# A change to a kernel

A Trainium2 kernel in Tile. Each change is traced through the code before it is run; then its result is given, and at the end why.

## The inputs

From the reference program:

~~~python
D_MODEL = 1024
BATCH = 1
SEQ = 256
DEPTH = 2
D_CONV = D_MODEL
CONV_WIDTH = 3
RET_HEADS = 4
RET_QK_DIM = 128
RET_V_DIM = 256
RET_QK = RET_HEADS * RET_QK_DIM
RET_V = RET_HEADS * RET_V_DIM
CHUNK = 128
ROPE_BASE = 10000.0
D_FF = 4 * D_MODEL
EPS = 1e-6
MAX_START = 1024
IN_SIZES = (D_CONV, D_CONV, D_CONV, RET_QK, RET_QK, RET_V, RET_V, D_MODEL, D_MODEL)
D_IN = 3 * D_CONV + 2 * RET_QK + 2 * RET_V + 2 * D_MODEL
kernel_name = "hybrid_conv_retention_gated_block"
_drawn_inputs = setup_inputs
def setup_inputs(seed: int = 0) -> dict:
    key = jax.random.key(seed)
    ks = jax.random.split(key, 14)
    f32 = jnp.float32
    def dense(k, fan_in, fan_out):
        return jax.random.normal(k, (DEPTH, fan_in, fan_out), f32) * (fan_in ** -0.5)
    def gain(k, shape):
        return 1.0 + 0.02 * jax.random.normal(k, shape, f32)
    x = jax.random.normal(ks[0], (BATCH, SEQ, D_MODEL), f32)
    start = jax.random.randint(ks[1], (BATCH, 1), 0, MAX_START, dtype=jnp.int32)
    positions = (start + jnp.arange(SEQ, dtype=jnp.int32)[None, :]).astype(jnp.int32)
    return {
        "x": x,
        "positions": positions,
        "norm_mix": gain(ks[2], (DEPTH, D_MODEL)),
        "w_in": dense(ks[3], D_MODEL, D_IN),
        "conv_w": jax.random.normal(ks[4], (DEPTH, CONV_WIDTH, D_CONV), f32) * (CONV_WIDTH ** -0.5),
        "w_conv_out": dense(ks[5], D_CONV, D_MODEL),
        "ret_norm": gain(ks[6], (DEPTH, RET_V)),
        "w_ret_out": dense(ks[7], RET_V, D_MODEL),
        "w_o": dense(ks[8], D_MODEL, D_MODEL),
        "norm_mlp": gain(ks[9], (DEPTH, D_MODEL)),
        "w_up": dense(ks[10], D_MODEL, D_FF),
        "w_down": dense(ks[11], D_FF, D_MODEL),
        "norm_final": gain(ks[12], (D_MODEL,)),
    }
def setup_inputs(seed=0):
    import zlib
    import numpy as np
    out = dict(_drawn_inputs(seed))
    spreads = {}
    factors = {'ret_norm': 6.841, 'norm_final': 8.36, 'norm_mlp': 3.237}
    for name, (base, spread) in spreads.items():
        noise = np.random.default_rng([zlib.crc32(name.encode()), seed]).standard_normal(out[name].shape)
        drawn = base * np.exp(spread * noise) if base else spread * noise
        out[name] = __import__('jax').numpy.asarray(drawn.astype(out[name].dtype))
    for name, factor in factors.items():
        out[name] = (out[name] * factor).astype(out[name].dtype)
    return out
~~~

## The kernel

This version passes the check below.

~~~python
import math
from contextlib import ExitStack
import numpy as np
import concourse.bass as bass
import concourse.tile as tile
from concourse import mybir
from concourse._compat import with_exitstack
from concourse.masks import make_identity
F32 = mybir.dt.float32
F32R = mybir.dt.float32r
BF16 = mybir.dt.bfloat16
I32 = mybir.dt.int32
AF = mybir.ActivationFunctionType
ALU = mybir.AluOpType
P = 128
D = 1024
T = 256
KT = D // P
DEPTH = 2
HEADS = 4
DFF = 4096
EPS = 1e-6
NPAIR = 4
BLK = KT * 2 * P
FIRST = (1, 1, 2, 4)
WARM = 8
Q0, K0, V0, G0, GA0, GB0 = 3072, 3584, 4096, 5120, 6144, 7168
IN_ORDER = (
    [("q", Q0), ("q", Q0 + 256), ("k", K0), ("k", K0 + 256)]
    + [("v", V0 + 256 * i) for i in range(4)]
    + [("g", G0 + 256 * i) for i in range(4)]
    + [(n, o + 256 * i) for i in range(4) for n, o in (("cc", 1024), ("cu", 2048), ("cb", 0))]
    + [("ga", GA0 + 256 * i) for i in range(4)]
    + [("gb", GB0 + 256 * i) for i in range(4)]
)
BLOCKS_PER_LAYER = 32 + 4 * 3 + 16 + 16
G_MIX, G_MLP, G_RET, W_CONV, PER_LAYER = 0, 8, 16, 24, 48
@with_exitstack
def trunk_kernel(ctx, tc, xT, pos, w, par, cst, mask, out):
    nc = tc.nc
    PS = bass.MemoryType.PSUM
    const = ctx.enter_context(tc.tile_pool(name="const", bufs=1))
    raw_p = ctx.enter_context(tc.tile_pool(name="raw", bufs=3))
    hi_p = ctx.enter_context(tc.tile_pool(name="whi", bufs=3))
    lo_p = ctx.enter_context(tc.tile_pool(name="wlo", bufs=3))
    s8 = ctx.enter_context(tc.tile_pool(name="s8", bufs=11))
    tmp = ctx.enter_context(tc.tile_pool(name="tmp", bufs=8))
    small = ctx.enter_context(tc.tile_pool(name="small", bufs=4))
    sums = ctx.enter_context(tc.tile_pool(name="sums", bufs=1))
    bc = ctx.enter_context(tc.tile_pool(name="bc", bufs=1))
    ps_main = ctx.enter_context(tc.tile_pool(name="ps_main", bufs=5, space=PS))
    ps_misc = ctx.enter_context(tc.tile_pool(name="ps_misc", bufs=3, space=PS))
    n_par = par.shape[1]
    x = const.tile([P, KT, T], F32, name="x")
    ident = const.tile([P, P], F32, name="ident")
    ones = const.tile([P, P], F32, name="ones")
    idle = const.tile([P, 2 * T], BF16, name="idle")
    par_sb = const.tile([P, n_par], F32, name="par_sb")
    cst_sb = const.tile([P, 2], F32, name="cst_sb")
    mask_sb = const.tile([P, HEADS, T], F32, name="mask_sb")
    cos_t = const.tile([P, T], F32, name="cos_t")
    sin_t = const.tile([P, T], F32, name="sin_t")
    def stile(name, dt=F32):
        return s8.tile([P, KT, T], dt, tag="s8", name=name)
    def t2(name, dt=F32):
        return tmp.tile([P, 2, T], dt, tag="tmp", name=name)
    def split_block(raw, hi, lo, s):
        nc.scalar.copy(hi[:, s], raw[:, s])
        nc.vector.tensor_tensor(out=lo[:, s], in0=raw[:, s], in1=hi[:, s].bitcast(F32), op=ALU.subtract)
    def block_tiles():
        raw = raw_p.tile([P, BLK], F32, tag="raw", name="raw")
        whi = hi_p.tile([P, BLK], F32R, tag="whi", name="whi")
        wlo = lo_p.tile([P, BLK], F32R, tag="wlo", name="wlo")
        return raw, whi, wlo
    def load_block(i):
        raw, whi, wlo = block_tiles()
        nc.sync.dma_start(out=raw, in_=w[i])
        for p in range(2):
            split_block(raw, whi, wlo, slice(p * BLK // 2, (p + 1) * BLK // 2))
        return whi, wlo
    cnt = [0]
    ready = []
    def next_block(width=2 * P):
        i = cnt[0]
        cnt[0] += 1
        parts = ready.pop() if ready else load_block(i)
        return tuple(t.rearrange("p (k n) -> p k n", n=width) for t in parts)
    waiting = []
    def later(n, fn, *args):
        waiting.append([cnt[0] + n, fn, args])
    def run_waiting(everything=False):
        while True:
            due = [e for e in waiting if everything or e[0] <= cnt[0]]
            if not due:
                return
            waiting.remove(due[0])
            due[0][1](*due[0][2])
    def three(o, a, b, s, e, skip=True):
        (ah, al), (bh, bl) = a, b
        nc.tensor.matmul(o, lhsT=ah, rhs=bh, start=s, stop=False, skip_group_check=skip)
        nc.tensor.matmul(o, lhsT=ah, rhs=bl, start=False, stop=False, skip_group_check=skip)
        nc.tensor.matmul(o, lhsT=al, rhs=bh, start=False, stop=e, skip_group_check=skip)
    def proj(act, n_blocks=1):
        ps = ps_main.tile([P, 2, T], F32, tag="mm", name="ps")
        for b in range(n_blocks):
            whi, wlo = next_block()
            ahi, alo = act[b]
            for k in range(KT):
                for j in range(2):
                    c = slice(j * P, (j + 1) * P)
                    three(
                        ps[:, j, :], (whi[:, k, c], wlo[:, k, c]), (ahi[:, k, :], alo[:, k, :]),
                        b == 0 and k == 0 and j == 0, b == n_blocks - 1 and k == KT - 1,
                    )
            run_waiting()
        return ps
    def proj_one(act, n_blocks=2):
        ps = ps_main.tile([P, T], F32, tag="mm", name="ps1")
        n = 2 * KT
        for b in range(n_blocks):
            whi, wlo = next_block(P)
            for k in range(n):
                ahi, alo = act[(b * n + k) // KT]
                three(
                    ps, (whi[:, k, :], wlo[:, k, :]), (ahi[:, k % KT, :], alo[:, k % KT, :]),
                    b == 0 and k == 0, b == n_blocks - 1 and k == n - 1,
                )
            run_waiting()
        return ps
    def proj_tokens(act):
        ps = ps_main.tile([P, 2, T], F32, tag="mm", name="ps")
        whi, wlo = next_block()
        ahi, alo = act
        for k in range(KT):
            for j in range(2):
                c = slice(j * P, (j + 1) * P)
                (o, s, e) = (ps[:, j, :], k == 0 and j == 0, k == KT - 1)
                nc.tensor.matmul(o, lhsT=ahi[:, k, c], rhs=whi[:, k, :], start=s, stop=False, skip_group_check=True)
                nc.tensor.matmul(o, lhsT=ahi[:, k, c], rhs=wlo[:, k, :], start=False, stop=False, skip_group_check=True)
                nc.tensor.matmul(o, lhsT=alo[:, k, c], rhs=whi[:, k, :], start=False, stop=e, skip_group_check=True)
        run_waiting()
        return ps
    def split(src, hi, lo):
        nc.scalar.copy(hi, src)
        nc.vector.tensor_tensor(out=lo, in0=src, in1=hi.bitcast(F32), op=ALU.subtract)
    def rsqrt(y, v, scale, alloc):
        m, a = alloc("rs_m"), alloc("rs_a")
        yi = y.bitcast(I32)
        nc.vector.tensor_scalar(out=m, in0=v, scalar1=scale, scalar2=EPS, op0=ALU.mult, op1=ALU.add)
        nc.vector.tensor_scalar(
            out=yi, in0=m.bitcast(I32), scalar1=-0.5, scalar2=float(0x5F3759DF), op0=ALU.mult, op1=ALU.add
        )
        for _ in range(3):
            nc.vector.tensor_tensor(out=a, in0=y, in1=y, op=ALU.mult)
            nc.vector.scalar_tensor_tensor(out=a, in0=a, scalar=-0.5, in1=m, op0=ALU.mult, op1=ALU.mult)
            nc.vector.scalar_tensor_tensor(out=y, in0=a, scalar=1.5, in1=y, op0=ALU.add, op1=ALU.mult)
    def column_sums(o, src):
        nc.tensor.matmul(o, lhsT=ones, rhs=src, start=True, stop=True)
    class Norm:
        def __init__(self, gain, name):
            self.gain, self.name = gain, name
            self.sum = sums.tile([P, 2, T], F32, tag="sum", name=f"{name}_sum")
            if gain is not None:
                self.hi = stile(f"{name}_hi", F32R)
                self.lo = stile(f"{name}_lo", F32R)
        def split(self, k):
            g = self.gain[:, k:k + 1]
            nc.scalar.activation(self.hi[:, k, :], x[:, k, :], AF.Copy, scale=g)
            nc.vector.scalar_tensor_tensor(
                out=self.lo[:, k, :], in0=x[:, k, :], scalar=g, in1=self.hi[:, k, :].bitcast(F32),
                op0=ALU.mult, op1=ALU.subtract,
            )
        def square(self, p):
            s = slice(2 * p, 2 * p + 2)
            if p == 0:
                nc.scalar.activation(self.sum, x[:, s, :], AF.Square)
            else:
                sq = t2("sq")
                nc.scalar.activation(sq, x[:, s, :], AF.Square)
                nc.gpsimd.tensor_tensor(out=self.sum, in0=self.sum, in1=sq, op=ALU.add)
        def pair(self, p):
            for k in (2 * p, 2 * p + 1):
                self.split(k)
            self.square(p)
        def total(self):
            nc.gpsimd.tensor_tensor(
                out=self.sum[:, 0, :], in0=self.sum[:, 0, :], in1=self.sum[:, 1, :], op=ALU.add
            )
            st = ps_misc.tile([P, T], F32, tag="misc", name=f"{self.name}_st")
            column_sums(st, self.sum[:, 0, :])
            return st
    def gains(layer, at, n=KT):
        o = layer * PER_LAYER + at
        return par_sb[:, o:o + n]
    def both(t):
        return t.unsqueeze(1).broadcast_to([t.shape[0], 2, T])
    nc.vector.memset(idle, 0.0)
    nc.scalar.dma_start(out=par_sb, in_=par)
    norm = Norm(gains(0, G_MIX), "mix0")
    first = block_tiles()
    k0 = 0
    for n in FIRST:
        s = slice(k0 * 2 * P, (k0 + n) * 2 * P)
        nc.sync.dma_start(out=x[:, k0:k0 + n, :], in_=xT[:, k0:k0 + n, :])
        nc.sync.dma_start(out=first[0][:, s], in_=w[0, :, s])
        k0 += n
    for k in range(KT):
        norm.split(k)
        split_block(*first, slice(k * 2 * P, (k + 1) * 2 * P))
    ready.append(first[1:])
    warm = ps_misc.tile([P, 2 * T], F32, tag="misc", name="warm")
    for _ in range(WARM):
        nc.tensor.matmul(warm, lhsT=idle[:, :P], rhs=idle, start=True, stop=True)
    nc.gpsimd.dma_start(out=cst_sb, in_=cst)
    pos_i = const.tile([P, T], I32, name="pos_i")
    nc.gpsimd.dma_start(out=pos_i, in_=pos.broadcast_to([P, T]))
    nc.gpsimd.dma_start(out=mask_sb, in_=mask)
    make_identity(nc, ident)
    nc.gpsimd.memset(ones, 1.0)
    def rotation_tables():
        ang, n_, r, u, v = (tmp.tile([P, T], F32, tag="tmp", name=nm) for nm in ("ang", "turns", "red", "sh", "ch"))
        nc.vector.tensor_copy(ang, pos_i)
        nc.vector.tensor_scalar(out=ang, in0=ang, scalar1=cst_sb[:, 0:1], scalar2=None, op0=ALU.mult)
        big = 12582912.0
        nc.vector.tensor_scalar(
            out=n_, in0=ang, scalar1=1.0 / (2 * math.pi), scalar2=big, op0=ALU.mult, op1=ALU.add
        )
        nc.vector.tensor_scalar(out=n_, in0=n_, scalar1=big, scalar2=None, op0=ALU.subtract)
        c1, c2 = 6.0, 0.28125
        c3 = float(np.float32(round((2 * math.pi - c1 - c2) * 2.0 ** 17) / 2.0 ** 17))
        c4 = float(np.float32(2 * math.pi - c1 - c2 - c3))
        src = ang
        for c in (c1, c2, c3, c4):
            nc.vector.scalar_tensor_tensor(out=r, in0=n_, scalar=-c, in1=src, op0=ALU.mult, op1=ALU.add)
            src = r
        nc.scalar.activation(u, r, AF.Sin, scale=0.5)
        nc.vector.tensor_scalar(out=r, in0=r, scalar1=-1.0, scalar2=None, op0=ALU.mult)
        nc.vector.scalar_tensor_tensor(out=n_, in0=r, scalar=-1.0, in1=r, op0=ALU.mult, op1=ALU.max)
        nc.vector.tensor_scalar(
            out=n_, in0=n_, scalar1=-0.5, scalar2=math.pi / 2, op0=ALU.mult, op1=ALU.add
        )
        nc.scalar.activation(v, n_, AF.Sin)
        nc.vector.tensor_tensor(out=sin_t, in0=u, in1=v, op=ALU.mult)
        nc.vector.tensor_scalar(
            out=sin_t, in0=sin_t, scalar1=cst_sb[:, 1:2], scalar2=None, op0=ALU.mult
        )
        nc.vector.tensor_tensor(out=cos_t, in0=u, in1=u, op=ALU.mult)
        nc.vector.tensor_scalar(out=cos_t, in0=cos_t, scalar1=-2.0, scalar2=1.0, op0=ALU.mult, op1=ALU.add)
    for layer in range(DEPTH):
        act = [(norm.hi, norm.lo)]
        rr, rr2, cosq, sinq, cosk, sink = (
            bc.tile([P, T], F32, tag=n, name=n) for n in ("rr", "rr2", "cosq", "sinq", "cosk", "sink")
        )
        def factors(norm=norm):
            rsqrt(rr, norm.total(), 1.0 / D, lambda n: tmp.tile([P, T], F32, tag="tmp", name=n))
            nc.vector.tensor_tensor(out=rr2, in0=rr, in1=rr, op=ALU.mult)
            nc.vector.tensor_tensor(out=cosq, in0=cos_t, in1=rr, op=ALU.mult)
            nc.vector.tensor_tensor(out=sinq, in0=sin_t, in1=rr, op=ALU.mult)
            nc.gpsimd.tensor_tensor(out=cosk, in0=cos_t, in1=rr2, op=ALU.mult)
            nc.gpsimd.tensor_tensor(out=sink, in0=sin_t, in1=rr2, op=ALU.mult)
        if layer == 0:
            def begin():
                for p in range(NPAIR):
                    norm.square(p)
                rotation_tables()
                factors()
            later(1, begin)
        else:
            later(1, factors)
        qk = stile("qk")
        vt = s8.tile([P, 2, HEADS, T], F32, tag="s8", name="vt")
        sg = stile("sg")
        ta = tb = None
        yc_hi, yc_lo = stile("yc_hi", F32R), stile("yc_lo", F32R)
        yr_hi = yr_lo = None
        sc = None
        seen = {}
        def rotate(p, ps, cosr, sinr):
            d = qk[:, 2 * p:2 * p + 2, :]
            nc.vector.tensor_tensor(out=d, in0=ps, in1=both(cosr), op=ALU.mult)
            w_ = t2("rot")
            nc.vector.tensor_tensor(out=w_[0:64], in0=ps[64:128], in1=both(sinr[64:128, :]), op=ALU.mult)
            nc.vector.tensor_tensor(out=w_[64:128], in0=ps[0:64], in1=both(sinr[0:64, :]), op=ALU.mult)
            nc.gpsimd.tensor_tensor(out=d, in0=d, in1=w_, op=ALU.add)
        def value(h, ps):
            mu = small.tile([P, 2], F32, tag="mu", name="mu")
            nc.vector.tensor_reduce(out=mu, in_=ps, axis=mybir.AxisListType.X, op=ALU.add)
            nc.vector.tensor_scalar(out=mu, in0=mu, scalar1=1.0 / T, scalar2=None, op0=ALU.mult)
            for c in range(2):
                nc.vector.tensor_scalar(
                    out=vt[:, c, h, :], in0=ps[:, c, :], scalar1=mu[:, c:c + 1], scalar2=None, op0=ALU.subtract
                )
        def gate(p, ps):
            gr, th = t2("gr"), t2("th")
            nc.vector.tensor_tensor(out=gr, in0=ps, in1=both(rr), op=ALU.mult)
            nc.scalar.activation(th, gr, AF.Tanh, scale=0.5)
            nc.vector.scalar_tensor_tensor(
                out=sg[:, 2 * p:2 * p + 2, :], in0=th, scalar=1.0, in1=gr, op0=ALU.add, op1=ALU.mult
            )
        def merge_gate(dst, p, ps):
            d = dst[:, 2 * p:2 * p + 2, :]
            nc.vector.tensor_tensor(out=d, in0=ps, in1=both(rr), op=ALU.mult)
            nc.scalar.activation(d, d, AF.Tanh, scale=0.5)
        def conv_in(p, ps_u, z):
            nc.vector.tensor_tensor(out=z, in0=ps_u, in1=z, op=ALU.mult)
            acc = t2("acc")
            for j in range(2):
                k = 2 * p + j
                w0, w1, w2 = (gains(layer, W_CONV + KT * i + k, 1) for i in range(3))
                nc.scalar.activation(acc[:, j, :], z[:, j, :], AF.Copy, scale=w2)
                nc.vector.scalar_tensor_tensor(
                    out=acc[:, j, 1:], in0=z[:, j, :T - 1], scalar=w1, in1=acc[:, j, 1:], op0=ALU.mult, op1=ALU.add
                )
                nc.vector.scalar_tensor_tensor(
                    out=acc[:, j, 2:], in0=z[:, j, :T - 2], scalar=w0, in1=acc[:, j, 2:], op0=ALU.mult, op1=ALU.add
                )
            nc.gpsimd.tensor_tensor(out=acc, in0=acc, in1=both(rr), op=ALU.mult)
            return acc
        def conv_out(p, ps_b, acc):
            y = t2("y")
            nc.vector.tensor_tensor(out=y, in0=ps_b, in1=acc, op=ALU.mult)
            s = slice(2 * p, 2 * p + 2)
            split(y, yc_hi[:, s, :], yc_lo[:, s, :])
        def scores(h):
            ps = ps_misc.tile([P, T + P], F32, tag="misc", name="sc_ps")
            q, k = qk[:, h, :], qk[:, HEADS + h, :]
            nc.tensor.matmul(ps[:, :T], lhsT=k[:, :P], rhs=q, start=True, stop=True)
            nc.tensor.matmul(ps[:, T:], lhsT=k[:, P:], rhs=q[:, P:], start=True, stop=True)
            nc.vector.tensor_tensor(out=sc[:, h, :T], in0=ps[:, :T], in1=mask_sb[:, h, :], op=ALU.mult)
            nc.vector.tensor_tensor(out=sc[:, h, T:], in0=ps[:, T:], in1=mask_sb[:, h, :P], op=ALU.mult)
        def mix_values(h):
            ps = ps_misc.tile([P, 2, T], F32, tag="misc", name="o_ps")
            for j in range(2):
                c = slice(j * P, (j + 1) * P)
                nc.tensor.matmul(
                    ps[:, j, :], lhsT=vt[:, 0, h, c], rhs=sc[:, h, :T], start=True, stop=False, skip_group_check=True
                )
                nc.tensor.matmul(
                    ps[:, j, P:], lhsT=vt[:, 1, h, c], rhs=sc[:, h, T:], start=False, stop=True, skip_group_check=True
                )
            sq = t2("osq")
            nc.scalar.activation(sq, ps, AF.Square)
            s = slice(2 * h, 2 * h + 2)
            nc.vector.tensor_tensor(out=sg[:, s, :], in0=ps, in1=sg[:, s, :], op=ALU.mult)
            nc.gpsimd.tensor_tensor(out=osq[:, h, :], in0=sq[:, 0, :], in1=sq[:, 1, :], op=ALU.add)
        def head_out(i):
            st = ps_misc.tile([P, 2, T], F32, tag="misc", name="var_ps")
            column_sums(st, osq[:, 2 * i:2 * i + 2, :])
            rs = t2("rs")
            rsqrt(rs, st, 1.0 / T, t2)
            for h in range(2 * i, 2 * i + 2):
                y = t2("yr")
                for j in range(2):
                    nc.vector.scalar_tensor_tensor(
                        out=y[:, j, :], in0=sg[:, 2 * h + j, :], scalar=hg[:, 2 * h + j:2 * h + j + 1],
                        in1=rs[:, h - 2 * i, :], op0=ALU.mult, op1=ALU.mult,
                    )
                s = slice(2 * h, 2 * h + 2)
                split(y, yr_hi[:, s, :], yr_lo[:, s, :])
        hg = small.tile([P, KT], F32, tag="hg", name="hg")
        nc.gpsimd.tensor_scalar(out=hg, in0=gains(layer, G_RET), scalar1=0.5, scalar2=None, op0=ALU.mult)
        z = acc = None
        for name, _ in IN_ORDER:
            n = seen[name] = seen.get(name, -1) + 1
            if name == "v":
                value(n, proj_tokens(act[0]))
                continue
            if name == "cc" and n == 0:
                sc = s8.tile([P, HEADS, T + P], F32, tag="s8", name="sc")
                for h in range(HEADS):
                    later(1 + h, scores, h)
            elif name == "cu" and n == 1:
                osq = s8.tile([P, HEADS, T], F32, tag="osq", bufs=1, name="osq")
                for h in range(HEADS):
                    later(1 + h, mix_values, h)
            elif name == "cc" and n == 3:
                yr_hi, yr_lo = stile("yr_hi", F32R), stile("yr_lo", F32R)
                later(1, head_out, 0)
                later(2, head_out, 1)
            ps = proj(act)
            if name == "q":
                rotate(n, ps, cosq, sinq)
            elif name == "k":
                rotate(n + 2, ps, cosk, sink)
            elif name == "g":
                gate(n, ps)
            elif name == "cc":
                z = t2("z")
                nc.vector.tensor_tensor(out=z, in0=ps, in1=both(rr2), op=ALU.mult)
            elif name == "cu":
                acc = conv_in(n, ps, z)
            elif name == "cb":
                conv_out(n, ps, acc)
            elif name == "ga":
                ta = stile("ta") if n == 0 else ta
                merge_gate(ta, n, ps)
            elif name == "gb":
                tb = stile("tb") if n == 0 else tb
                merge_gate(tb, n, ps)
        for p in range(NPAIR):
            s = slice(2 * p, 2 * p + 2)
            ps = proj([(yc_hi, yc_lo)])
            nc.vector.scalar_tensor_tensor(
                out=ta[:, s, :], in0=ta[:, s, :], scalar=1.0, in1=ps, op0=ALU.add, op1=ALU.mult
            )
        mg_hi, mg_lo = stile("mg_hi", F32R), stile("mg_lo", F32R)
        for p in range(NPAIR):
            s = slice(2 * p, 2 * p + 2)
            ps = proj([(yr_hi, yr_lo)])
            nc.vector.scalar_tensor_tensor(
                out=tb[:, s, :], in0=tb[:, s, :], scalar=1.0, in1=ps, op0=ALU.add, op1=ALU.mult
            )
            m = t2("m")
            nc.vector.tensor_tensor(out=m, in0=ta[:, s, :], in1=tb[:, s, :], op=ALU.add)
            split(m, mg_hi[:, s, :], mg_lo[:, s, :])
        norm = Norm(gains(layer, G_MLP), f"mlp{layer}")
        for p in range(NPAIR):
            s = slice(2 * p, 2 * p + 2)
            ps = proj([(mg_hi, mg_lo)])
            nc.vector.scalar_tensor_tensor(
                out=x[:, s, :], in0=ps, scalar=0.5, in1=x[:, s, :], op0=ALU.mult, op1=ALU.add
            )
            norm.pair(p)
        rr2 = bc.tile([P, T], F32, tag="rr2", name="rr2m")
        def mlp_factor(norm=norm, rr2=rr2):
            st = norm.total()
            nc.vector.tensor_scalar(out=rr2, in0=st, scalar1=1.0 / D, scalar2=EPS, op0=ALU.mult, op1=ALU.add)
            nc.vector.reciprocal(rr2, rr2)
        later(1, mlp_factor)
        ups = []
        for p in range(DFF // 256):
            if p % 4 == 0:
                ups.append((stile("u_hi", F32R), stile("u_lo", F32R)))
            s = slice(2 * (p % 4), 2 * (p % 4) + 2)
            ps = proj([(norm.hi, norm.lo)])
            rl = t2("rl")
            nc.scalar.activation(rl, ps, AF.Relu)
            u = t2("u")
            nc.gpsimd.tensor_tensor(out=u, in0=rl, in1=rl, op=ALU.mult)
            split(u, ups[-1][0][:, s, :], ups[-1][1][:, s, :])
        last = layer == DEPTH - 1
        norm = Norm(None if last else gains(layer + 1, G_MIX), f"mix{layer + 1}")
        for p in range(NPAIR - last):
            s = slice(2 * p, 2 * p + 2)
            ps = proj(ups, 4)
            d = t2("d")
            nc.vector.tensor_tensor(out=d, in0=ps, in1=both(rr2), op=ALU.mult)
            nc.vector.tensor_tensor(out=x[:, s, :], in0=x[:, s, :], in1=d, op=ALU.add)
            norm.pair(p) if not last else norm.square(p)
    gf = par_sb[:, DEPTH * PER_LAYER:DEPTH * PER_LAYER + KT]
    o = stile("o")
    st = ps_misc.tile([P, 2], F32, tag="misc", name="st")
    def sums_of(sq, start, stop):
        for c in range(2):
            nc.tensor.matmul(
                st[:, c:c + 1], lhsT=sq[:, c * P:(c + 1) * P], rhs=ones[:, 0:1],
                start=start and c == 0, stop=stop, skip_group_check=True,
            )
    def weigh(k):
        nc.scalar.activation(o[:, k, :], x[:, k, :], AF.Copy, scale=gf[:, k:k + 1])
    for k in range(KT - 2):
        weigh(k)
    nc.gpsimd.tensor_tensor(out=norm.sum[:, 0, :], in0=norm.sum[:, 0, :], in1=norm.sum[:, 1, :], op=ALU.add)
    later(2, sums_of, norm.sum[:, 0, :], True, False)
    for k in (KT - 2, KT - 1):
        ps = proj_one(ups)
        d, sq = (tmp.tile([P, T], F32, tag="tmp", name=n) for n in ("d1", "sq1"))
        nc.vector.tensor_tensor(out=d, in0=ps, in1=rr2, op=ALU.mult)
        nc.vector.tensor_tensor(out=x[:, k, :], in0=x[:, k, :], in1=d, op=ALU.add)
        nc.scalar.activation(sq, x[:, k, :], AF.Square)
        weigh(k)
        if k == KT - 2:
            later(1, sums_of, sq, False, False)
        else:
            sums_of(sq, False, True)
    r = small.tile([P, 2], F32, tag="r", name="r")
    rsqrt(r, st, 1.0 / D, lambda n: small.tile([P, 2], F32, tag=n, name=n))
    rb = ps_misc.tile([P, T], F32, tag="misc", name="rb")
    for c in range(2):
        nc.tensor.matmul(
            rb[:, c * P:(c + 1) * P], lhsT=r[:, c:c + 1].broadcast_to([P, P]), rhs=ident, start=True, stop=True
        )
    rs = tmp.tile([P, T], F32, tag="tmp", name="rs1")
    nc.scalar.copy(rs, rb)
    for k0, n, mul, store in (
        (0, 1, nc.gpsimd, nc.gpsimd), (2, 2, nc.vector, nc.sync), (1, 1, nc.gpsimd, nc.gpsimd),
        (4, 2, nc.vector, nc.scalar), (6, 2, nc.vector, nc.sync),
    ):
        s = slice(k0, k0 + n)
        src = rs if mul is nc.gpsimd else rb
        mul.tensor_tensor(out=o[:, s, :], in0=o[:, s, :], in1=src.unsqueeze(1).broadcast_to([P, n, T]), op=ALU.mult)
        store.dma_start(out=out[:, s, :], in_=o[:, s, :])
def _feature_tiles(a):
    a = a.reshape(a.shape[:-1] + (KT, P))
    return np.moveaxis(a, -1, 0)
def _blocks(w, starts, width=256):
    out = []
    for r in range(0, w.shape[0], D):
        out.append(
            np.stack([w[r:r + D, c:c + width].reshape(KT, P, width).transpose(1, 0, 2).reshape(P, -1) for c in starts])
        )
    return out
def _constants():
    half = P // 2
    freq = (10000.0 ** (-np.arange(half, dtype=np.float64) / half)).astype(np.float32)
    cst = np.empty((P, 2), np.float32)
    cst[:, 0] = np.concatenate([freq, freq])
    cst[:half, 1], cst[half:, 1] = 2.0, -2.0
    lg = np.log1p(-np.exp2(-5.0 - np.arange(HEADS, dtype=np.float64)))
    rel = np.arange(T)[None, :] - np.arange(P)[:, None]
    m = np.where(rel[:, None, :] >= 0, np.exp(lg[None, :, None] * np.maximum(rel, 0)[:, None, :]), 0.0)
    return cst, (m * P ** -0.5).astype(np.float32)
def kernel(x, positions, norm_mix, w_in, conv_w, w_conv_out, ret_norm, w_ret_out, w_o, norm_mlp, w_up, w_down, norm_final):
    import concourse.bacc as bacc
    from concourse.bass_utils import run_bass_kernel_spmd
    f = lambda a: np.asarray(a)
    x, positions = f(x), f(positions)
    xT = np.ascontiguousarray(x[0].T.reshape(KT, P, T).transpose(1, 0, 2))
    blocks = []
    quarter = [256 * i for i in range(NPAIR)]
    for l in range(DEPTH):
        blocks += _blocks(f(w_in)[l], [c for _, c in IN_ORDER])
        for m in (w_conv_out, w_ret_out, w_o):
            blocks += _blocks(f(m)[l], quarter)
        blocks += _blocks(f(w_up)[l], [256 * i for i in range(DFF // 256)])
        down = np.stack(_blocks(f(w_down)[l], quarter)).transpose(1, 0, 2, 3)
        if l == DEPTH - 1:
            down, tail = down[:NPAIR - 1], down[NPAIR - 1].reshape(2, 2, P, KT, 2, P)
            blocks.append(down.reshape(-1, P, BLK))
            blocks.append(tail.transpose(4, 0, 2, 1, 3, 5).reshape(-1, P, BLK))
        else:
            blocks.append(down.reshape(-1, P, BLK))
    w = np.concatenate(blocks)
    par = []
    for l in range(DEPTH):
        par += [_feature_tiles(f(a)[l]) for a in (norm_mix, norm_mlp, ret_norm)]
        par.append(_feature_tiles(f(conv_w)[l]).reshape(P, -1))
    par.append(_feature_tiles(f(norm_final)))
    cst, mask = _constants()
    arrays = {
        "xT": xT, "pos": positions.reshape(1, T), "w": w, "par": np.ascontiguousarray(np.concatenate(par, axis=1)),
        "cst": cst, "mask": mask,
    }
    nc = bacc.Bacc("TRN2", target_bir_lowering=False, num_devices=1)
    args = [
        nc.dram_tensor(n, a.shape, mybir.dt.from_np(a.dtype), kind="ExternalInput").ap() for n, a in arrays.items()
    ]
    args.append(nc.dram_tensor("out", (P, KT, T), F32, kind="ExternalOutput").ap())
    with tile.TileContext(nc) as tc:
        trunk_kernel(tc, *args)
    r = run_bass_kernel_spmd(nc, [arrays], core_ids=[0])
    o = r.results[0]["out"]
    return np.ascontiguousarray(o.transpose(1, 0, 2).reshape(D, T).T).reshape(1, T, D)
~~~

## The check

Each version is built for the chip and then run in the instruction-level simulator with its race detector on. The run must end, and the outputs must be finite and agree with the reference within bounds. A version can fail by a data race, a semaphore race, a deadlock, NaN or inf, wrong values, a read of memory that it has not written, or a refusal by the build. The simulator fills memory that was never written with NaN and refuses most reads of bytes that still belong to an earlier tile. Tile gives a tile its slot at its first write; tiles of one tag take their slots in the order in which the code first writes them, while other ready work may be reordered; a deadlock over slots is found when the kernel is built.

## Change 1, to the kernel above

~~~diff
--- before.py
+++ after.py
@@ -22,8 +22,8 @@
 EPS = 1e-6
 NPAIR = 4
 BLK = KT * 2 * P
-FIRST = (1, 1, 2, 4)
-WARM = 8
+FIRST = ((1, 1, 2, 4), (2, 2, 4))
+WARM = 9
 Q0, K0, V0, G0, GA0, GB0 = 3072, 3584, 4096, 5120, 6144, 7168
 IN_ORDER = (
     [("q", Q0), ("q", Q0 + 256), ("k", K0), ("k", K0 + 256)]
@@ -53,7 +53,10 @@
     n_par = par.shape[1]
     x = const.tile([P, KT, T], F32, name="x")
     ident = const.tile([P, P], F32, name="ident")
-    ones = const.tile([P, P], F32, name="ones")
+    eps = const.tile([P, 1], F32, name="eps")
+    eps2 = const.tile([P, 1], F32, name="eps2")
+    ones = const.tile([P, P], F32R, name="ones")
+    ones_f = const.tile([P, P], F32, name="ones_f")
     idle = const.tile([P, 2 * T], BF16, name="idle")
     par_sb = const.tile([P, n_par], F32, name="par_sb")
     cst_sb = const.tile([P, 2], F32, name="cst_sb")
@@ -143,6 +146,10 @@
     def split(src, hi, lo):
         nc.scalar.copy(hi, src)
         nc.vector.tensor_tensor(out=lo, in0=src, in1=hi.bitcast(F32), op=ALU.subtract)
+    def newton(y, a, m):
+        nc.vector.tensor_tensor(out=a, in0=y, in1=y, op=ALU.mult)
+        nc.vector.scalar_tensor_tensor(out=a, in0=a, scalar=-0.5, in1=m, op0=ALU.mult, op1=ALU.mult)
+        nc.vector.scalar_tensor_tensor(out=y, in0=a, scalar=1.5, in1=y, op0=ALU.add, op1=ALU.mult)
     def rsqrt(y, v, scale, alloc):
         m, a = alloc("rs_m"), alloc("rs_a")
         yi = y.bitcast(I32)
@@ -151,11 +158,12 @@
             out=yi, in0=m.bitcast(I32), scalar1=-0.5, scalar2=float(0x5F3759DF), op0=ALU.mult, op1=ALU.add
         )
         for _ in range(3):
-            nc.vector.tensor_tensor(out=a, in0=y, in1=y, op=ALU.mult)
-            nc.vector.scalar_tensor_tensor(out=a, in0=a, scalar=-0.5, in1=m, op0=ALU.mult, op1=ALU.mult)
-            nc.vector.scalar_tensor_tensor(out=y, in0=a, scalar=1.5, in1=y, op0=ALU.add, op1=ALU.mult)
+            newton(y, a, m)
     def column_sums(o, src):
-        nc.tensor.matmul(o, lhsT=ones, rhs=src, start=True, stop=True)
+        hi, lo = (tmp.tile(list(src.shape), F32R, tag="tmp", name=n) for n in ("sum_hi", "sum_lo"))
+        split(src, hi, lo)
+        nc.tensor.matmul(o, lhsT=ones, rhs=hi, start=True, stop=False)
+        nc.tensor.matmul(o, lhsT=ones, rhs=lo, start=False, stop=True)
     class Norm:
         def __init__(self, gain, name):
             self.gain, self.name = gain, name
@@ -195,28 +203,38 @@
     def both(t):
         return t.unsqueeze(1).broadcast_to([t.shape[0], 2, T])
     nc.vector.memset(idle, 0.0)
+    nc.vector.memset(eps, EPS)
+    nc.scalar.activation(eps2, eps, AF.Square)
     nc.scalar.dma_start(out=par_sb, in_=par)
     norm = Norm(gains(0, G_MIX), "mix0")
-    first = block_tiles()
+    begun = [block_tiles() for _ in FIRST]
     k0 = 0
-    for n in FIRST:
+    for n in FIRST[0]:
         s = slice(k0 * 2 * P, (k0 + n) * 2 * P)
         nc.sync.dma_start(out=x[:, k0:k0 + n, :], in_=xT[:, k0:k0 + n, :])
-        nc.sync.dma_start(out=first[0][:, s], in_=w[0, :, s])
+        nc.sync.dma_start(out=begun[0][0][:, s], in_=w[0, :, s])
+        k0 += n
+    k0 = 0
+    for n in FIRST[1]:
+        s = slice(k0 * 2 * P, (k0 + n) * 2 * P)
+        nc.sync.dma_start(out=begun[1][0][:, s], in_=w[1, :, s])
         k0 += n
     for k in range(KT):
         norm.split(k)
-        split_block(*first, slice(k * 2 * P, (k + 1) * 2 * P))
-    ready.append(first[1:])
+        split_block(*begun[0], slice(k * 2 * P, (k + 1) * 2 * P))
+    for k in range(0, KT, 2):
+        split_block(*begun[1], slice(k * 2 * P, (k + 2) * 2 * P))
+    ready.extend(b[1:] for b in reversed(begun))
     warm = ps_misc.tile([P, 2 * T], F32, tag="misc", name="warm")
     for _ in range(WARM):
         nc.tensor.matmul(warm, lhsT=idle[:, :P], rhs=idle, start=True, stop=True)
-    nc.gpsimd.dma_start(out=cst_sb, in_=cst)
+    make_identity(nc, ident)
+    nc.gpsimd.memset(ones_f, 1.0)
+    nc.gpsimd.tensor_copy(ones, ones_f)
     pos_i = const.tile([P, T], I32, name="pos_i")
-    nc.gpsimd.dma_start(out=pos_i, in_=pos.broadcast_to([P, T]))
-    nc.gpsimd.dma_start(out=mask_sb, in_=mask)
-    make_identity(nc, ident)
-    nc.gpsimd.memset(ones, 1.0)
+    def late_loads():
+        nc.sync.dma_start(out=cst_sb, in_=cst)
+        nc.sync.dma_start(out=pos_i, in_=pos.broadcast_to([P, T]))
     def rotation_tables():
         ang, n_, r, u, v = (tmp.tile([P, T], F32, tag="tmp", name=nm) for nm in ("ang", "turns", "red", "sh", "ch"))
         nc.vector.tensor_copy(ang, pos_i)
@@ -260,13 +278,13 @@
             nc.gpsimd.tensor_tensor(out=sink, in0=sin_t, in1=rr2, op=ALU.mult)
         if layer == 0:
             def begin():
+                late_loads()
                 for p in range(NPAIR):
                     norm.square(p)
                 rotation_tables()
-                factors()
             later(1, begin)
-        else:
-            later(1, factors)
+            later(2, nc.sync.dma_start, mask_sb, mask)
+        later(3, factors)
         qk = stile("qk")
         vt = s8.tile([P, 2, HEADS, T], F32, tag="s8", name="vt")
         sg = stile("sg")
@@ -436,16 +454,15 @@
             rl = t2("rl")
             nc.scalar.activation(rl, ps, AF.Relu)
             u = t2("u")
-            nc.gpsimd.tensor_tensor(out=u, in0=rl, in1=rl, op=ALU.mult)
+            nc.gpsimd.tensor_tensor(out=u, in0=rl, in1=both(rr2), op=ALU.mult)
+            nc.gpsimd.tensor_tensor(out=u, in0=u, in1=rl, op=ALU.mult)
             split(u, ups[-1][0][:, s, :], ups[-1][1][:, s, :])
         last = layer == DEPTH - 1
         norm = Norm(None if last else gains(layer + 1, G_MIX), f"mix{layer + 1}")
         for p in range(NPAIR - last):
             s = slice(2 * p, 2 * p + 2)
             ps = proj(ups, 4)
-            d = t2("d")
-            nc.vector.tensor_tensor(out=d, in0=ps, in1=both(rr2), op=ALU.mult)
-            nc.vector.tensor_tensor(out=x[:, s, :], in0=x[:, s, :], in1=d, op=ALU.add)
+            nc.vector.tensor_tensor(out=x[:, s, :], in0=ps, in1=x[:, s, :], op=ALU.add)
             norm.pair(p) if not last else norm.square(p)
     gf = par_sb[:, DEPTH * PER_LAYER:DEPTH * PER_LAYER + KT]
     o = stile("o")
@@ -453,43 +470,44 @@
     def sums_of(sq, start, stop):
         for c in range(2):
             nc.tensor.matmul(
-                st[:, c:c + 1], lhsT=sq[:, c * P:(c + 1) * P], rhs=ones[:, 0:1],
+                st[:, c:c + 1], lhsT=sq[:, c * P:(c + 1) * P], rhs=ones_f[:, 0:1],
                 start=start and c == 0, stop=stop, skip_group_check=True,
             )
     def weigh(k):
         nc.scalar.activation(o[:, k, :], x[:, k, :], AF.Copy, scale=gf[:, k:k + 1])
     for k in range(KT - 2):
         weigh(k)
+    nc.scalar.activation(eps2, eps, AF.Sqrt)
     nc.gpsimd.tensor_tensor(out=norm.sum[:, 0, :], in0=norm.sum[:, 0, :], in1=norm.sum[:, 1, :], op=ALU.add)
     later(2, sums_of, norm.sum[:, 0, :], True, False)
     for k in (KT - 2, KT - 1):
         ps = proj_one(ups)
-        d, sq = (tmp.tile([P, T], F32, tag="tmp", name=n) for n in ("d1", "sq1"))
-        nc.vector.tensor_tensor(out=d, in0=ps, in1=rr2, op=ALU.mult)
-        nc.vector.tensor_tensor(out=x[:, k, :], in0=x[:, k, :], in1=d, op=ALU.add)
+        sq = tmp.tile([P, T], F32, tag="tmp", name="sq1")
+        nc.vector.tensor_tensor(out=x[:, k, :], in0=ps, in1=x[:, k, :], op=ALU.add)
         nc.scalar.activation(sq, x[:, k, :], AF.Square)
         weigh(k)
         if k == KT - 2:
             later(1, sums_of, sq, False, False)
         else:
             sums_of(sq, False, True)
-    r = small.tile([P, 2], F32, tag="r", name="r")
-    rsqrt(r, st, 1.0 / D, lambda n: small.tile([P, 2], F32, tag=n, name=n))
+    m, r, a = (small.tile([P, 2], F32, tag=n, name=n) for n in ("fin_m", "fin_r", "fin_a"))
+    nc.scalar.activation(r, st, AF.Sqrt, scale=1.0 / D, bias=eps)
+    nc.vector.tensor_scalar(out=m, in0=st, scalar1=1.0 / D, scalar2=EPS, op0=ALU.mult, op1=ALU.add)
+    nc.vector.reciprocal(r, r)
+    newton(r, a, m)
     rb = ps_misc.tile([P, T], F32, tag="misc", name="rb")
     for c in range(2):
         nc.tensor.matmul(
             rb[:, c * P:(c + 1) * P], lhsT=r[:, c:c + 1].broadcast_to([P, P]), rhs=ident, start=True, stop=True
         )
-    rs = tmp.tile([P, T], F32, tag="tmp", name="rs1")
-    nc.scalar.copy(rs, rb)
-    for k0, n, mul, store in (
-        (0, 1, nc.gpsimd, nc.gpsimd), (2, 2, nc.vector, nc.sync), (1, 1, nc.gpsimd, nc.gpsimd),
-        (4, 2, nc.vector, nc.scalar), (6, 2, nc.vector, nc.sync),
-    ):
+    k0 = 0
+    for i, n in enumerate((1, 2, 2, 2, 1)):
         s = slice(k0, k0 + n)
-        src = rs if mul is nc.gpsimd else rb
-        mul.tensor_tensor(out=o[:, s, :], in0=o[:, s, :], in1=src.unsqueeze(1).broadcast_to([P, n, T]), op=ALU.mult)
-        store.dma_start(out=out[:, s, :], in_=o[:, s, :])
+        nc.vector.tensor_tensor(
+            out=o[:, s, :], in0=o[:, s, :], in1=rb.unsqueeze(1).broadcast_to([P, n, T]), op=ALU.mult
+        )
+        (nc.scalar if i % 2 else nc.sync).dma_start(out=out[:, s, :], in_=o[:, s, :])
+        k0 += n
 def _feature_tiles(a):
     a = a.reshape(a.shape[:-1] + (KT, P))
     return np.moveaxis(a, -1, 0)
~~~

### Trace

1. Inventory, in the diff's order.
- `FIRST` becomes two tuples and `WARM` becomes 9.
- The const pool gains `eps`, `eps2` and `ones_f`. `ones` becomes F32R.
- `newton` is cut out of `rsqrt`.
- `column_sums` splits its source into two tag "tmp" tiles and issues two matmuls.
- The prologue adds two memsets/activations and loads blocks 0 and 1 into `begun`. `ready` gets two entries.
- The cst, pos and mask loads move from the gpsimd queue before the loop into `late_loads` and a `later(2, ...)`.
- `begin` loses `factors()`. Both layers now use `later(3, factors)`.
- The MLP applies `rr2` to `u` instead of after the down projection.
- The final norm uses Sqrt, reciprocal and one `newton`. The output is stored in five pieces, all multiplied on Vector.

2. Prologue blocks. `begun` holds two triples, and raw, whi and wlo have 3 slots each. `FIRST[0]` covers k0 = 0, 1, 2, 4 with widths 1, 1, 2, 4, giving 8. `FIRST[1]` covers 0, 2, 4 with widths 2, 2, 4, giving 8. The block 1 split steps 0, 2, 4, 6, each two tiles wide, so it covers all 2048 columns. `ready.extend(b[1:] for b in reversed(begun))` stores [block 1, block 0], and `ready.pop()` returns block 0 at i = 0 and block 1 at i = 1. Then `load_block(2)` takes the third slots. The order matches `w`.

3. Space. Const before: 8192+512+512+1024+416+32+4096+1024+1024+1024 = 17856. The weights are 9 × 8192 = 73728, s8 is 90112, osq 4096, tmp 16384, sums 2048, bc 6144, and small is 5 tags × 4 × 32 = 640. The sum is 211008. The change adds 32+32+512 = 576, and the small tags still number five (mu, hg, fin_m, fin_r, fin_a). The new total is 211584 bytes. The Trainium skill's page "SBUF — State Buffer" puts the usable space at about 208 KiB, so about 1,200 bytes remain.

4. `column_sums`. `ones` is written by `nc.gpsimd.tensor_copy(ones, ones_f)`, after `nc.gpsimd.memset(ones_f, 1.0)`. hi and lo are F32R, written by `split`, whose bitcast reads hi back as F32. The output is at most [P, 2, T] fp32 = 2 KiB, one bank. The first matmul has start=True and the second has start=False on the same columns, so the second adds. The sources are SBUF (`self.sum`, `osq`). Two extra tmp slots of 8 are taken and released after the two matmuls, before rs_m and rs_a are needed. No cycle is visible.

5. The delayed queue, layer 0. At loop entry `cnt[0]` is 0. `later(1, begin)` is due at 1, `later(2, nc.sync.dma_start, mask_sb, mask)` at 2, and `later(3, factors)` at 3. Does every consumer come after its producer?
- Trip 0, name "q": `ps = proj(act)` calls `next_block`, so cnt = 1, then `run_waiting()` runs `begin`. That issues `late_loads`, four squares and `rotation_tables`, which write `cos_t` and `sin_t`. The cst and pos loads precede their reads in `ang` and `cst_sb`.
- `factors` has due value 3, and `e[0] <= cnt[0]` is 3 <= 1, false. It stays queued.
- `proj` returns, and `rotate(0, ps, cosq, sinq)` is traced immediately.

6. What `rotate` reads. Its first instruction is `nc.vector.tensor_tensor(out=d, in0=ps, in1=both(cosr), op=ALU.mult)` with cosr = `cosq`. The next two read `sinq[64:128, :]` and `sinq[0:64, :]`. The tiles come from `bc.tile(...)` at the top of the layer, and the only write to `cosq` is `nc.vector.tensor_tensor(out=cosq, in0=cos_t, in1=rr, op=ALU.mult)` inside `factors`. No other line writes it under that name.

7. Could reordering rescue it? Dependencies come from the order in which instructions are traced. The read at trip 0 has no earlier write to depend on, and the later write only becomes a write after that read. Trip 1, the second "q", has cnt = 2, and 3 <= 2 is false, so `rotate(1, ps, cosq, sinq)` reads the same unwritten tiles. At trip 2, "k", cnt = 3, `factors` runs inside `proj`, and `rotate(2, ps, cosk, sink)` is then served. Only the two query trips come too early, and they do so on every schedule.

8. Layer 1 has the same delay: its new `cosq` and `sinq` tiles reuse the one slot of their tags and are read twice before `factors`. That slot still belongs to layer 0's tile until the new one is written. Layer 0 meets the fault first.

9. Mask. The due value is 2, so the load is traced in trip 1. The first reader is `scores`, queued at the first "cc", after twelve blocks. The positional arguments are (out, in_). It closes on that order.

10. MLP scaling. `mlp_factor` is due one block later, inside the first up projection, and the first `both(rr2)` read for `u` follows that `proj`. The factor 1/(mean+eps) multiplies relu² per token and commutes with the down projection, so dropping `d` is consistent. The gpsimd operands `rl`, `rr2` and `u` are all SBUF.

11. Tail. `eps` is written by a Vector memset and serves as a [P, 1] bias. `r` = sqrt(mean+eps), then its reciprocal, then one Newton step with `m`. The ones column now comes from fp32 `ones_f`, matching the fp32 `sq`. Widths 1, 2, 2, 2, 1 total 8. Each Vector multiply has one PSUM input, `rb`. Nothing fails here.

12. Weighing. The sole fault found is certain: `cosq` and `sinq` are read by the first rotation before any instruction has written them. It would be met as a read of a never-written tile, at tracing or in the simulator. NaN in `qk` is only its consequence if the read were let through. The forecast is a read of unwritten memory.

Verdict before the run: it reads memory that it has not written, or goes out of bounds (chance of passing: 3 in 100).

### Result

The version read memory that it had not written, or went out of bounds.

~~~text
RuntimeError: Attempt to read data for sbuf tensor cosq_183 (id: 30) accessed memory that's uninitialized
~~~

## Trying a fix

Steps 5 to 7 found this fault: `cosq_183` (id: 30) is the tile `cosq`, read by `rotate(0, ps, cosq, sinq)` at block count 1 while `later(3, factors)` still holds its only write back. A due value one block after loop entry puts that write first in both layers.

~~~diff
--- before.py
+++ after.py
@@ -285,5 +285,5 @@
             later(1, begin)
             later(2, nc.sync.dma_start, mask_sb, mask)
-        later(3, factors)
+        later(1, factors)
         qk = stile("qk")
         vt = s8.tile([P, 2, HEADS, T], F32, tag="s8", name="vt")
~~~

In layer 0, `begin` is queued before `factors`, so at count 1 the tables, squares and factors are traced before `rotate`; layer 1 follows the same rule. The mask stays due at 2, ahead of `scores`. No tile is added, so 211584 bytes stand. Remaining risk lies in parts the first fault hid: the F32R column sums, the moved `rr2` factor and the Sqrt tail; and in the two more tag "tmp" tiles in the new trace order. Each closes on reading. Chance of passing: 90 in 100.

The patched version passed the check.

The pass confirms that with `factors` due one block after loop entry the first rotation reads written tiles, and that the rest of the change holds in the simulator; the patched version was not run on a chip. The patch cures the fault by trace order. It gives up the two-block delay of `factors`. The other place to mend is the two query calls of `rotate`, which could be queued behind `factors` with the delay kept.

## Why change 1 failed

The check fails a read of memory that has not been written. Tile makes a read wait only for writes traced before it, so a tile's write must be traced before its first read. Before the change, `begin` called `factors()` in layer 0 and layer 1 used `later(1, factors)`, so both writes stood before the first `rotate`. By the code, a chip would be harmed too (not run): both query blocks would be scaled by whatever bytes the slots held.

The trace in hindsight. The forecast was right. Steps 5 to 7 decided it and hold: due value 3 against counts 1 and 2, with `rotate` traced straight after `proj`. The space sum in step 3 recounts to 211008, then 211584, with about 1,200 bytes left under about 208 KiB. The twelve blocks before the first "cc" in step 9 also recount: 2, 2, 4 and 4. The failing run did not show the layer 1 case of step 8 or test the later steps. The patched version has the early read in neither layer, and its pass agrees with the steps that found nothing wrong in the mask load, the MLP scaling and the tail.

To carry over. When a change delays a queued producer by a block count, run the count for the first trips and compare each consumer's trace position with the due value; where a consumer is called directly after the projection, either the producer must be due by that projection or the consumer must be queued behind it.
